# A change to a kernel

A Trainium2 kernel in raw Bass for eight cores. Each change is traced through the code before it is run; then its result is given, and at the end why.

## The inputs

From the reference program:

~~~python
D_MODEL = 1024
BATCH = 4
SEQ = 4096
DEPTH = 1
HEAD_DIM = 64
MIX_WIDTH = D_MODEL
A_WIDTH = MIX_WIDTH // 2
B_WIDTH = MIX_WIDTH - A_WIDTH
A_HEADS = A_WIDTH // HEAD_DIM
B_Q_HEADS = B_WIDTH // HEAD_DIM
B_KV_HEADS = 2
B_KV_WIDTH = B_KV_HEADS * HEAD_DIM
IN_WIDTH = 3 * A_WIDTH + B_WIDTH + 2 * B_KV_WIDTH
A_CONFIGS = ((128, 1), (512, 4), (2048, 16))
A_BLOCK = 64
B_HALF_WINDOW = 128
B_BLOCK = 128
N_GROUPS = 4
EXPERTS_PER_GROUP = 8
N_EXPERTS = N_GROUPS * EXPERTS_PER_GROUP
TOP_K = 2
D_EXPERT = D_MODEL // 2
PLE_DIM = 256
EPS = 1e-6
NEG = -1e30
kernel_name = "hybrid_dilated_swa_hiermoe_encoder"
def setup_inputs(seed: int = 0) -> dict:
    key = jax.random.key(seed)
    ks = jax.random.split(key, 20)
    f32 = jnp.float32
    def nrm(k, shape, scale):
        return jax.random.normal(k, shape, f32) * scale
    def gain(k, shape):
        return 1.0 + 0.05 * jax.random.normal(k, shape, f32)
    return {
        "x": nrm(ks[0], (BATCH, SEQ, D_MODEL), 1.0),
        "p": nrm(ks[1], (DEPTH, BATCH, SEQ, PLE_DIM), 1.0),
        "g_mix": gain(ks[2], (DEPTH, D_MODEL)),
        "w_in": nrm(ks[3], (DEPTH, D_MODEL, IN_WIDTH), D_MODEL ** -0.5),
        "sink": nrm(ks[4], (DEPTH, B_Q_HEADS), 0.5),
        "g_grp_a": gain(ks[5], (DEPTH, A_WIDTH)),
        "g_grp_b": gain(ks[6], (DEPTH, B_WIDTH)),
        "w_out": nrm(ks[7], (DEPTH, MIX_WIDTH, D_MODEL), MIX_WIDTH ** -0.5),
        "g_ffn": gain(ks[8], (DEPTH, D_MODEL)),
        "w_router_group": nrm(ks[9], (DEPTH, D_MODEL, N_GROUPS), D_MODEL ** -0.5),
        "b_router_group": nrm(ks[10], (DEPTH, N_GROUPS), 0.01),
        "w_router_expert": nrm(ks[11], (DEPTH, D_MODEL, N_EXPERTS), D_MODEL ** -0.5),
        "b_router_expert": nrm(ks[12], (DEPTH, N_EXPERTS), 0.01),
        "w_expert_gate": nrm(ks[13], (DEPTH, N_EXPERTS, D_MODEL, D_EXPERT), D_MODEL ** -0.5),
        "w_expert_up": nrm(ks[14], (DEPTH, N_EXPERTS, D_MODEL, D_EXPERT), D_MODEL ** -0.5),
        "w_expert_down": nrm(ks[15], (DEPTH, N_EXPERTS, D_EXPERT, D_MODEL), D_EXPERT ** -0.5),
        "g_ple": gain(ks[16], (DEPTH, D_MODEL)),
        "w_ple_gate": nrm(ks[17], (DEPTH, D_MODEL, D_MODEL), D_MODEL ** -0.5),
        "w_ple_proj": nrm(ks[18], (DEPTH, PLE_DIM, D_MODEL), PLE_DIM ** -0.5),
        "g_final": gain(ks[19], (D_MODEL,)),
    }
~~~

## The kernel

This version passes the check below. Parts that the changes do not touch are left out, as marked.

~~~python
import os
from contextlib import ExitStack
import numpy as np
import concourse.bass as bass
import concourse.mybir as mybir
from concourse.bass_utils import run_bass_kernel_spmd
F32 = mybir.dt.float32
BF16 = mybir.dt.bfloat16
I32 = mybir.dt.int32
U8 = mybir.dt.uint8
AF = mybir.ActivationFunctionType
ALU = mybir.AluOpType
# ... lines 13 to 16 left out
ARENA = 209920
NEXP = 32
CAP = 192
# ... lines 20 to 22 left out
class Buf:
    __slots__ = ("name", "w", "r")
    def __init__(self, name):
        self.name = name
        self.w = None
        self.r = {}
class Sched:
    ENG = ("pe", "act", "dve", "pool", "sp")
    def __init__(self, nc, stack, tag=""):
# ... lines 32 to 41 left out
        self.last = {}
        for e in ("pe", "act", "dve", "pool"):
            self.sems[e] = stack.enter_context(nc.semaphore("s_" + tag + e))
# ... lines 45 to 76 left out
    def op(self, eng, fn, reads=(), writes=()):
        waits = self._need(eng, self._deps(reads, writes))
        self.cnt[eng] += 1
        tok = (eng, self.cnt[eng])
        self.prog.append((eng, waits, fn, tok, 1))
        for b in reads:
            if b.r.get(eng, 0) < tok[1]:
                b.r[eng] = tok[1]
        for b in writes:
            b.w = tok
            b.r = {}
        return tok
    def dma(self, q, fn, reads=(), writes=(), sem=None):
        if sem is None:
# ... lines 91 to 97 left out
        self.prog.append((q, waits, fn, tok, 16))
# ... lines 99 to 105 left out
    def here(self, eng, fn, reads=()):
        waits = self._need(eng, self._deps(reads, ()))
        self.prog.append((eng, waits, fn, None, 0))
    def barrier(self, skip=()):
        toks = [(k, v) for k, v in self.cnt.items() if v > 0 and k not in skip]
        for e in self.ENG:
            waits = self._need(e, toks)
            if waits:
                self.prog.append((e, waits, None, None, 0))
# ... lines 115 to 129 left out
        while v not in self.rank[k]:
# ... lines 131 to 155 left out
class Arena:
# ... lines 157 to 159 left out
        self.top = 0
    def alloc(self, free, dtype):
        es = 4 if dtype in (F32, I32) else 2
        n = es
        for s in free:
            n *= s
        off = (self.top + 63) // 64 * 64
        assert off + n <= self.n, ("arena overflow", off + n, self.n)
        self.top = off + n
        v = self.t[:, off:off + n].bitcast(dtype)
        if len(free) == 2:
            v = v.rearrange("p (a b) -> p a b", a=free[0])
        elif len(free) == 3:
            v = v.rearrange("p (a b c) -> p a b c", a=free[0], b=free[1])
        return v
def build_nc():
    nc = bass.Bass("TRN2", target_bir_lowering=False)
    def din(name, shape):
        return nc.dram_tensor(name, list(shape), F32, kind="ExternalInput").ap()
# ... lines 179 to 198 left out
    yd = nc.dram_tensor("yd", [CAP * NEXP, 1024], F32).ap()
    xo = nc.dram_tensor("xo", [NTOK * NEXP, 1024], BF16).ap()
    yov = nc.dram_tensor("yov", [NTOK * NEXP, 1024], F32).ap()
    with ExitStack() as stack:
        S = Sched(nc, stack)
        A = Arena(nc, ARENA)
        ps = nc.alloc_psum_tensor("ps", [128, 8, 512], F32)
        b_ps = [Buf("ps%d" % i) for i in range(8)]
        def psb(i):
            return ps[:, i, :]
        def psb16(i):
            return ps[:, i, :].bitcast(BF16)
        ident_f = A.alloc((128,), F32)
        ident_b = A.alloc((128,), BF16)
# ... lines 213 to 230 left out
        before = A.alloc((128,), BF16)
# ... lines 232 to 245 left out
        b_ident, b_gall, b_gT, b_wr, b_rbias, b_esink, b_gfin = [Buf(n) for n in
# ... lines 247 to 257 left out
        S.op("pool", lambda e: e.affine_select(out=before, in_=every, pattern=[[1, 128]],
                                               compare_op=ALU.is_gt, fill=0.0, base=0, channel_multiplier=-1),
# ... lines 260 to 263 left out
        S.op("dve", lambda e: e.memset(thr[:, 0:1], float(CAP)), reads=[b_rc], writes=[b_rc])
        S.op("dve", lambda e: e.memset(mrun, 0.0), writes=[b_mrun])
        S.op("pool", lambda e: e.memset(ident_f, 0.0), writes=[b_ident])
        S.op("pool", lambda e: e.affine_select(out=ident_f, in_=ident_f, pattern=[[-1, 128]],
                                               compare_op=ALU.not_equal, fill=1.0, base=0, channel_multiplier=1),
             reads=[b_ident], writes=[b_ident])
        S.op("dve", lambda e: e.tensor_copy(out=ident_b, in_=ident_f), reads=[b_ident], writes=[b_ident])
        S.op("pool", lambda e: e.memset(gall, 0.0), writes=[b_gall])
        for i, (g, nk) in enumerate(((g_mix, 8), (g_ffn, 8), (g_ple, 8))):
# ... lines 273 to 283 left out
        S.dma("sp", lambda e: e.dma_start(out=rbias[:, 0:4], in_=b_rg.partition_broadcast(128)),
              writes=[b_rbias])
        S.dma("sp", lambda e: e.dma_start(out=rbias[:, 4:36], in_=b_re.partition_broadcast(128)),
              writes=[b_rbias])
        S.dma("sp", lambda e: e.dma_start(out=esink, in_=sink.partition_broadcast(128)),
              writes=[b_esink])
        S.op("act", lambda e: e.activation(out=esink, in_=esink, func=AF.Exp), reads=[b_esink], writes=[b_esink])
        S.op("pe", lambda e: e.transpose(out=psb(0)[:, 0:32], in_=gall[0:32, :], identity=ident_f[0:32, 0:32]),
# ... lines 292 to 297 stand in the diff
            S.op("act", lambda e: e.activation(out=tmp, in_=tmp, func=AF.Sqrt), reads=bufs, writes=bufs)
            S.op("dve", lambda e: e.reciprocal(out=out, in_=tmp), reads=bufs, writes=bufs)
        R1 = A.alloc((65536 // 2,), BF16)
        QT_A = R1[:, 0:8192].rearrange("p (a b) -> p a b", a=4)
        KT_A = R1[:, 8192:8192 + 12288].rearrange("p (a b) -> p a b", a=4)
        VT_A = R1[:, 20480:20480 + 12288].rearrange("p (a b) -> p a b", a=4)
        x1 = R1.bitcast(F32).rearrange("p (t d) -> p t d", t=16)
        r2_off = A.top
        QT_B = A.alloc((4, 2048), BF16)
        KT_B = A.alloc((2, 2176), BF16)
# ... lines 308 to 313 stand in the diff
        junk = A.alloc((1024,), BF16)
        wblk = [A.alloc((8, 768), BF16) for _ in range(2)]
        st1 = A.alloc((24, 4), F32)
        wkb = A.alloc((8, 2, 128), BF16)
        b_wkb = Buf("wkb")
        for g_ in range(2):
            for hh_ in range(2):
# ... lines 321 to 330 left out
        def load_wblk(bi):
            S.dma("pool", lambda e, bi=bi: e.dma_start(
                out=wblk[bi % 2], in_=w_in[:, 768 * bi:768 * (bi + 1)].rearrange("(k p) c -> p k c", p=128)),
                writes=[b_wblk[bi % 2]])
        load_wblk(0)
        load_wblk(1)
        gmb = gT[:, 0:8].unsqueeze(2).to_broadcast([128, 8, 128])
        for t in range(24):
# ... lines 339 to 345 left out
            S.op("dve", lambda e, t=t, s=s: e.tensor_scalar(out=xn[s], in0=xs[s], scalar1=st1[:, t, 2:3],
                                                            scalar2=None, op0=ALU.mult),
                 reads=[b_xs[s], b_st1[t]], writes=[b_xn[s]])
            pb = t % 2
            for k in range(8):
                S.op("pe", lambda e, k=k, s=s, pb=pb: e.transpose(out=psb16(pb)[:, 128 * k:128 * (k + 1)],
                                                                  in_=xn[s][:, 128 * k:128 * (k + 1)],
                                                                  identity=ident_b),
                     reads=[b_xn[s], b_ident], writes=[b_ps[pb]])
            S.op("dve", lambda e, t=t, pb=pb: e.tensor_tensor(
                out=hT[:, :, 128 * t:128 * (t + 1)],
                in0=psb16(pb).rearrange("p (k t) -> p k t", k=8), in1=gmb, op=ALU.mult),
                reads=[b_ps[pb], b_gT], writes=[b_hT[t // 4]])
        evac_rr = [0]
        def evac(out_ap, in_ap, reads, writes):
            evac_rr[0] += 1
            if evac_rr[0] % 2 == 0:
                S.op("act", lambda e: e.copy(out=out_ap, in_=in_ap), reads=reads, writes=writes)
            else:
                S.op("dve", lambda e: e.tensor_copy(out=out_ap, in_=in_ap), reads=reads, writes=writes)
        pbank = [2]
        def proj_fm(wb, lhs_fn, dst, dbuf, tok_blocks):
            for (t0, n) in tok_blocks:
                pb = pbank[0]
                pbank[0] = 2 + (pbank[0] - 2 + 1) % 6
                for k in range(8):
                    S.op("pe", lambda e, k=k, pb=pb, t0=t0, n=n: e.matmul(
                        psb(pb)[:, 0:n], lhsT=lhs_fn(k), rhs=hT[:, k, t0:t0 + n], start=(k == 0), stop=(k == 7)),
                        reads=[wb, b_hT[t0 // 512]], writes=[b_ps[pb]])
                evac(dst[:, t0:t0 + n], psb(pb)[:, 0:n], [b_ps[pb]], [dbuf])
# ... lines 376 to 379 left out
        for j in range(4):
            proj_fm(b_wblk[0], lambda k, j=j: w0[:, k, 128 * j:128 * (j + 1)], QT_A[:, j, :], b_QA, tb_own)
        for j in range(2):
            proj_fm(b_wblk[0], lambda k, j=j: w0[:, k, 512 + 128 * j:512 + 128 * (j + 1)], KT_A[:, j, :], b_KA, tb_all)
        load_wblk(2)
        for j in range(2):
            proj_fm(b_wblk[1], lambda k, j=j: w1[:, k, 128 * j:128 * (j + 1)], KT_A[:, 2 + j, :], b_KA, tb_all)
        for j in range(4):
            proj_fm(b_wblk[1], lambda k, j=j: w1[:, k, 256 + 128 * j:256 + 128 * (j + 1)], VT_A[:, j, :], b_VA, tb_all)
        for j in range(4):
            proj_fm(b_wblk[0], lambda k, j=j: w0[:, k, 128 * j:128 * (j + 1)], QT_B[:, j, :], b_QB, tb_own)
# ... lines 391 to 396 stand in the diff
            S.dma("sp", lambda e, ei=ei: e.dma_start(
                out=xd.rearrange("(p r) d -> p r d", p=128)[:, 4 * ei:4 * ei + 4, :],
                in_=junk4.unsqueeze(1).to_broadcast([128, 4, 1024])),
                reads=[b_junk4, b_fill], sem="d_fill")
        b_fill.w = ("d_fill", S.cnt["d_fill"])
        S.barrier()
        S.emit()
# ... lines 404 to 572 stand in the diff
                    S.op("pe", lambda e, pv=pv, tt=tt, t=t: e.transpose(
                        out=pv[:, tt, :], in_=a[0:65, 128 * t:128 * (t + 1)], identity=ident_f[0:65, 0:65]),
                        reads=[b_acc[acc_i], b_ident], writes=[b_ps[bk]])
                rd = rden[:, acc_i, t0:t0 + n]
                if sink_h is not None:
                    S.op("dve", lambda e, pv=pv, n=n, rd=rd: e.tensor_scalar(
                        out=rd, in0=pv[:, 0:n, 64], scalar1=esink[:, sink_h:sink_h + 1], scalar2=None, op0=ALU.add),
                        reads=[b_ps[bk], b_esink], writes=[b_rden[acc_i]])
                    S.op("dve", lambda e, rd=rd: e.reciprocal(out=rd, in_=rd), reads=[b_rden[acc_i]],
                         writes=[b_rden[acc_i]])
                else:
                    S.op("dve", lambda e, pv=pv, n=n, rd=rd: e.reciprocal(out=rd, in_=pv[:, 0:n, 64]),
                         reads=[b_ps[bk]], writes=[b_rden[acc_i]])
                S.op("dve", lambda e, pv=pv, n=n, rd=rd, t0=t0: e.tensor_tensor(
# ... lines 587 to 755 stand in the diff
            ns = len(stages)
            for i in range(n + ns - 1):
                for s_, f_ in enumerate(stages):
                    t_ = i - s_
                    if 0 <= t_ < n:
                        f_(t_)
        A.top = r2_off
        wout_b = A.alloc((8, 1024), BF16)
        xs3 = [A.alloc((1024,), F32) for _ in range(3)]
        assert A.top <= r3_off
        A.top = after_o
        mixn = [A.alloc((1024,), BF16) for _ in range(3)]
        mixT = [A.alloc((8, 128), BF16) for _ in range(2)]
        h2 = [A.alloc((1024,), F32) for _ in range(2)]
        h2f = [A.alloc((8, 128), F32) for _ in range(2)]
# ... lines 771 to 774 left out
        m_end = A.top
# ... lines 776 to 784 left out
        NSLOT = 4
        W_OFF = [(ARENA - 24576) // 64 * 64]
# ... lines 787 to 798 left out
        def load_expert(ei):
            s_ = ei % NSLOT
# ... lines 801 to 815 left out
        def a3_s0(t):
# ... lines 817 to 824 left out
            for k in range(8):
                S.op("pe", lambda e, k=k: e.transpose(
                    out=psb16(pb)[:, 128 * k:128 * (k + 1)], in_=mixn[s][:, 128 * k:128 * (k + 1)],
                    identity=ident_b), reads=[b_mixn[s], b_ident], writes=[b_ps[pb]])
        def a3_s1(t):
# ... lines 830 to 834 left out
            for hf in range(2):
                ob = 2 + (2 * t + hf) % 3
# ... lines 837 to 841 left out
        def a3_s2(t):
            s = t % 3
            for hf in range(2):
                ob = 2 + (2 * t + hf) % 3
# ... lines 846 to 852 left out
        def m1_s0(t):
# ... lines 854 to 859 left out
            for k in range(8):
                bk = 6 + k // 4
                S.op("pe", lambda e, k=k, bk=bk: e.transpose(
                    out=psb(bk)[:, 128 * (k % 4):128 * (k % 4 + 1)], in_=h2[s][:, 128 * k:128 * (k + 1)],
                    identity=ident_f), reads=[b_h2[s], b_ident], writes=[b_ps[bk]])
        def m1_s1(t):
            s = t % 2
            for hh in range(2):
                bk = 6 + hh
# ... lines 869 to 872 left out
            c0 = 36 * (t % 4)
# ... lines 874 to 978 left out
        def pipeline_back(n, stages):
            ns = len(stages)
# ... lines 981 to 985 left out
        A.top = moe_off
# ... lines 987 to 998 left out
        HC = CAP // 2
        all_xd = [b for bs in b_xd for b in bs]
        moe_al = [b_mixT[0], b_mixT[1], b_h2[0], b_h2[1], b_h2f[0], b_h2f[1], b_gffn, b_rt, b_mb, b_mbx]
        class Stage:
# ... lines 1003 to 1011 left out
            def turn_x(self, i):
                s = i % 2
                for k in range(8):
                    for j in range(2):
                        c0 = (k % 4) * CAP + HC * j
                        self.T.op("pe", lambda e, k=k, j=j, c0=c0: e.transpose(
                            out=psb16(k // 4)[:, c0:c0 + HC], in_=xtok[s][0:HC, j, 128 * k:128 * (k + 1)],
                            identity=ident_b[0:HC, 0:HC]), reads=[self.xt[s]], writes=[self.ps[k // 4]])
                for hh in range(2):
                    src = psb16(hh)[:, 0:4 * CAP].rearrange("p (k t) -> p k t", k=4)
                    dst = hT_e[s][:, 4 * hh:4 * hh + 4, :]
# ... lines 1023 to 1028 left out
            def up(self, i, sl):
                s = i % 2
                for fp in range(2):
                    gb, ub = 2 + 2 * fp, 3 + 2 * fp
                    for (bk, wt, j) in ((gb, wg_b, 0), (ub, wu_b, 1)):
                        for f in (2 * fp, 2 * fp + 1):
                            c0 = CAP * (f % 2)
# ... lines 1036 to 1047 left out
            def down(self, i, sl, dst):
                s = i % 2
                for j in range(2):
                    for hf in range(2):
                        bk = 6 + hf
# ... lines 1053 to 1076 left out
        for ei in range(NEXP):
# ... lines 1078 to 1085 left out
        A.top = W_OFF[1]
# ... lines 1087 to 1089 left out
        A.top = W_OFF[2]
# ... lines 1091 to 1120 left out
        A.top = W_OFF[3]
# ... lines 1122 to 1129 left out
        with nc.If(rounds > 1):
# ... lines 1131 to 1135 left out
            for z in range(0, NZ, 16):
                T.dma("sp", lambda e, z=z: e.dma_start(
                    out=xo.rearrange("(p r) d -> p r d", p=128)[:, z:z + 16, :],
                    in_=zb.unsqueeze(1).to_broadcast([128, 16, 1024])), reads=[q_z], sem="d_qf")
                T.dma("sp", lambda e, z=z: e.dma_start(
                    out=yov.rearrange("(p r) d -> p r d", p=128)[:, z:z + 16, :],
                    in_=oz.unsqueeze(1).to_broadcast([128, 16, 1024])), reads=[q_z], sem="d_qf")
# ... lines 1143 to 1165 left out
            with nc.Fori(0, (rounds - 1) * STEP, STEP) as r0:
                with nc.Fori(0, NEXP) as ex_:
                    ob_ps = [Buf("ps%d" % i) for i in range(8)]
                    ob = [[Buf(n + "0"), Buf(n + "1")] for n in ("xt", "ht", "hd", "sg", "yo", "yd")]
# ... lines 1170 to 1176 left out
                    rows = lambda v: v[bass.ds(ex_, 1), bass.ds(r0, CAP), :].rearrange("o r d -> (o r) d")
# ... lines 1178 to 1229 left out
        def p_s0(t):
# ... lines 1231 to 1235 left out
            for k in range(8):
                S.op("pe", lambda e, k=k: e.transpose(
                    out=psb16(pb)[:, 128 * k:128 * (k + 1)], in_=xn4[s][:, 128 * k:128 * (k + 1)],
                    identity=ident_b), reads=[b_xn4[s], b_ident], writes=[b_ps[pb]])
            tp = 2 + t % 2
            for c in range(2):
                S.op("pe", lambda e, c=c: e.transpose(
                    out=psb16(tp)[:, 128 * c:128 * (c + 1)], in_=pbf[s][:, 128 * c:128 * (c + 1)],
                    identity=ident_b), reads=[b_pbf[s], b_ident], writes=[b_ps[tp]])
# ... lines 1245 to 1344 left out
~~~

## The check

Each version is built for the chip and then run in the instruction-level simulator with its race detector on. The run must end, and the outputs must be finite and agree with the reference within bounds. A version can fail by a data race, a semaphore race, a deadlock, NaN or inf, wrong values, a read of memory that it has not written, or a refusal by the build. The simulator fills memory that was never written with NaN and refuses most reads of bytes that still belong to an earlier tile.

## Change 1, to the kernel above

~~~diff
--- before.py
+++ after.py
@@ -292,6 +292,14 @@
              reads=[b_gall, b_ident], writes=[b_ps[0]])
         S.op("dve", lambda e: e.tensor_copy(out=gT, in_=psb(0)[:, 0:32]), reads=[b_ps[0]], writes=[b_gT])
         base = A.top
+        TAB_OFF = ARENA - 12288
+        keep = A.top
+        A.top = TAB_OFF
+        TA = A.alloc((12, 256), BF16)
+        TB = A.alloc((8, 384), BF16)
+        A.top = keep
+        b_tab = Buf("tab")
+        CFG = ((128, 1), (512, 4), (2048, 16))
         def rstd_ops(ssq, tmp, out, n, bufs):
             S.op("dve", lambda e: e.tensor_scalar(out=tmp, in0=ssq, scalar1=1.0 / n, scalar2=EPS,
                                                   op0=ALU.mult, op1=ALU.add), reads=bufs, writes=bufs)
@@ -308,6 +316,23 @@
         VT_B = A.alloc((2176,), BF16)
         r3_off = A.top
         b_QA, b_KA, b_VA, b_QB, b_KB, b_VB = [Buf(n) for n in ("QA", "KA", "VA", "QB", "KB", "VB")]
+        tmpf = R1.bitcast(F32)
+        for T_, W_, half, exps in ((TA, 256, 64, range(-8, 4)), (TB, 384, 128, range(-1, -9, -1))):
+            ti = tmpf[:, 0:W_].bitcast(I32)
+            ta, tb_, tc = [tmpf[:, 512 * i:512 * i + W_] for i in (1, 2, 3)]
+            S.op("pool", lambda e, ti=ti, W_=W_, half=half: e.iota(ti, pattern=[[-1, W_]], base=half,
+                                                                  channel_multiplier=1), writes=[b_QA])
+            S.op("dve", lambda e, ta=ta, ti=ti: e.tensor_copy(out=ta, in_=ti), reads=[b_QA], writes=[b_QA])
+            S.op("dve", lambda e, ta=ta, tb_=tb_: e.tensor_scalar(out=tb_, in0=ta, scalar1=-1.0, scalar2=None,
+                                                                  op0=ALU.mult), reads=[b_QA], writes=[b_QA])
+            S.op("dve", lambda e, ta=ta, tb_=tb_: e.tensor_max(out=ta, in0=ta, in1=tb_), reads=[b_QA], writes=[b_QA])
+            S.op("dve", lambda e, ta=ta, tc=tc, half=half: e.tensor_scalar(
+                out=tc, in0=ta, scalar1=float(half) + 0.5, scalar2=-131072.0, op0=ALU.is_gt, op1=ALU.mult),
+                reads=[b_QA], writes=[b_QA])
+            for i_, x_ in enumerate(exps):
+                S.op("dve", lambda e, T_=T_, i_=i_, x_=x_, ta=ta, tc=tc: e.scalar_tensor_tensor(
+                    out=T_[:, i_, :], in0=ta, scalar=-8.0 * 2.0 ** x_, in1=tc, op0=ALU.mult, op1=ALU.add),
+                    reads=[b_QA], writes=[b_QA, b_tab])
         hT = A.alloc((8, NLOC), BF16)
         xs = [A.alloc((1024,), F32) for _ in range(2)]
         xn = [A.alloc((1024,), BF16) for _ in range(2)]
@@ -391,6 +416,7 @@
         for g in range(2):
             proj_fm(b_wkb, lambda k, g=g: wkb[:, k, g, :], KT_B[:, g, :], b_KB, tb_b)
         proj_fm(b_wblk[0], lambda k: w0[:, k, 640:768], VT_B, b_VB, tb_b)
+        assert A.top <= TAB_OFF
         b_fill = Buf("fill")
         S.op("dve", lambda e: e.memset(junk4, 0.0), writes=[b_junk4])
         for ei in range(CAP * NEXP // 512):
@@ -404,169 +430,82 @@
         A.top = r3_off
         o_tm = A.alloc((16, 1024), BF16)
         after_o = A.top
-        WA = A.alloc((24, 256), BF16)
-        WB = A.alloc((8, 384), BF16)
         Vc = [A.alloc((32, 2, 65), BF16) for _ in range(2)]
         acc = [A.alloc((2048,), F32) for _ in range(2)]
-        NEB = 4
-        Eb = [A.alloc((512,), F32) for _ in range(NEB)]
-        PT = [A.alloc((512,), BF16) for _ in range(NEB)]
-        trel_i = A.alloc((128,), I32)
-        trel = A.alloc((128,), F32)
-        aabs = A.alloc((128,), F32)
-        amask = A.alloc((128,), F32)
-        etmp = [A.alloc((128,), F32) for _ in range(2)]
+        NPT = 10
+        PT = [A.alloc((2, 512), BF16) for _ in range(NPT)]
         rden = A.alloc((2, 16), F32)
+        assert A.top <= TAB_OFF, A.top
         b_o = [Buf("o%d" % t) for t in range(16)]
-        b_WA, b_WB = Buf("WA"), Buf("WB")
         b_Vc = [Buf("Vc0"), Buf("Vc1")]
         b_acc = [Buf("acc0"), Buf("acc1")]
-        b_E = [Buf("E%d" % i) for i in range(NEB)]
-        b_PT = [Buf("PT%d" % i) for i in range(NEB)]
-        b_trel, b_aabs, b_amask = Buf("trel"), Buf("aabs"), Buf("amask")
-        b_etmp = [Buf("etmp0"), Buf("etmp1")]
+        b_PT = [Buf("PT%d" % i) for i in range(NPT)]
         b_rden = [Buf("rden0"), Buf("rden1")]
-        S.op("pool", lambda e: e.iota(trel_i, pattern=[[1, 128]], base=0, channel_multiplier=-1), writes=[b_trel])
-        S.op("dve", lambda e: e.tensor_copy(out=trel, in_=trel_i), reads=[b_trel], writes=[b_trel])
         S.op("pool", lambda e: e.memset(Vc[0][:, :, :, 64:65], 1.0), writes=[b_Vc[0]])
         S.op("pool", lambda e: e.memset(Vc[1][:, :, :, 64:65], 1.0), writes=[b_Vc[1]])
-        wcount = [0]
-        aab, amk, b_ab = {}, {}, {}
-        for off, half in ((64, 64), (-64, 64), (128, 128), (0, 128), (-128, 128)):
-            aab[off] = A.alloc((128,), F32)
-            amk[off] = A.alloc((128,), F32)
-            b_ab[off] = Buf("ab%d" % off)
-            S.op("dve", lambda e, off=off: e.tensor_scalar(out=etmp[0], in0=trel, scalar1=float(off), scalar2=None,
-                                                           op0=ALU.add),
-                 reads=[b_trel], writes=[b_etmp[0]])
-            S.op("dve", lambda e: e.tensor_scalar(out=etmp[1], in0=etmp[0], scalar1=-1.0, scalar2=None,
-                                                  op0=ALU.mult),
-                 reads=[b_etmp[0]], writes=[b_etmp[1]])
-            S.op("dve", lambda e, off=off: e.tensor_max(out=aab[off], in0=etmp[0], in1=etmp[1]),
-                 reads=[b_etmp[0], b_etmp[1]], writes=[b_ab[off]])
-            S.op("dve", lambda e, off=off, half=half: e.tensor_single_scalar(
-                out=amk[off], in_=aab[off], scalar=float(half) + 0.5, op=ALU.is_le),
-                reads=[b_ab[off]], writes=[b_ab[off]])
-        def gen_entries(off, entries):
-            for (ns, out_ap, wbuf) in entries:
-                i = wcount[0] % 2
-                wcount[0] += 1
-                S.op("act", lambda e, ns=ns, i=i: e.activation(out=etmp[i], in_=aab[off], func=AF.Exp,
-                                                               scale=float(ns)),
-                     reads=[b_ab[off]], writes=[b_etmp[i]])
-                S.op("dve", lambda e, i=i, out_ap=out_ap: e.tensor_tensor(out=out_ap, in0=etmp[i], in1=amk[off],
-                                                                          op=ALU.mult),
-                     reads=[b_etmp[i], b_ab[off]], writes=[wbuf])
-        CFG = ((128, 1), (512, 4), (2048, 16))
-        slopes = [2.0 ** (-(h + 1)) for h in range(8)]
-        b_WAp = [Buf("WAp%d" % i) for i in range(4)]
-        def gen_pair_tables(jp):
-            for part, off in ((0, 64), (1, -64)):
-                ent = []
-                for c, (_, d) in enumerate(CFG):
-                    for h in (2 * jp, 2 * jp + 1):
-                        ent.append((-slopes[h] * d, WA[:, c * 8 + h, 128 * part:128 * (part + 1)], b_WAp[jp]))
-                gen_entries(off, ent)
-        def gen_b_tables():
-            for part, off in ((0, 128), (1, 0), (2, -128)):
-                gen_entries(off, [(-slopes[h], WB[:, h, 128 * part:128 * (part + 1)], b_WB) for h in range(8)])
-        gen_pair_tables(0)
-        rot = {"st": 0, "e": 0, "pt": 0, "ot": 0}
-        pending = []
-        ST_BANKS = (0, 1, 2, 3)
         OT_BANKS = (4, 5)
-        VTR_BANK = 6
-        EP_BANKS = (6, 7, 6)
-        SKEW = 2
-        def submit(front, back):
-            front()
-            if len(pending) >= SKEW:
-                pending.pop(0)()
-            pending.append(back)
-        def flush():
-            while pending:
-                for bk_ in pending.pop(0):
-                    bk_()
-        jobq = {0: [], 1: []}
-        cur_q = [None]
-        def run_job(blocks, actmul, segs, evac_fn, Kb, Qb, Vb, accb):
-            st_ = {}
-            def assign():
-                st_["sb"] = ST_BANKS[rot["st"] % len(ST_BANKS)]
-                rot["st"] += 1
-                st_["ei"] = rot["e"] % NEB
-                rot["e"] += 1
-                st_["pi"] = rot["pt"] % NEB
-                rot["pt"] += 1
-            def qk():
-                sb = st_["sb"]
-                return [(lambda c0=c0, w=w, nk=nk, kt_ap=kt_ap, q_ap=q_ap: S.op(
-                    "pe", lambda e: e.matmul(psb(sb)[0:nk, c0:c0 + w], lhsT=kt_ap, rhs=q_ap, start=True, stop=True),
-                    reads=[Kb, Qb], writes=[b_ps[sb]])) for (c0, w, nk, kt_ap, q_ap) in blocks]
-            def rest():
-                sb, ei, pi = st_["sb"], st_["ei"], st_["pi"]
-                for (rows, vf, w_ap, wbuf) in actmul:
-                    S.op("act", lambda e, rows=rows, vf=vf: e.activation(
-                        out=vf(Eb[ei])[0:rows], in_=vf(psb(sb))[0:rows], func=AF.Exp, scale=0.125),
-                        reads=[b_ps[sb]], writes=[b_E[ei]])
-                for (rows, vf, w_ap, wbuf) in actmul:
-                    S.op("dve", lambda e, rows=rows, vf=vf, w_ap=w_ap: e.tensor_tensor(
-                        out=vf(PT[pi])[0:rows], in0=vf(Eb[ei])[0:rows], in1=w_ap[0:rows], op=ALU.mult),
-                        reads=[b_E[ei], wbuf], writes=[b_PT[pi]])
-            def back():
-                pi = st_["pi"]
+        EP_BANKS = (6, 7)
+        rot = {"st": 0, "pt": 0, "ot": 0, "ep": 0}
+        def next_ep():
+            rot["ep"] += 1
+            return EP_BANKS[rot["ep"] % 2]
+        def unit_front(u):
+            sb = 2 * (rot["st"] % 2)
+            rot["st"] += 1
+            pi = rot["pt"] % NPT
+            rot["pt"] += 1
+            u["pi"] = pi
+            nk, regs, Kb, Qb = u["nk"], u["regs"], u["Kb"], u["Qb"]
+            w = regs[-1][0] + regs[-1][1]
+            uni = len(set((r_[1], r_[4]) for r_ in regs)) == 1
+            for e_ in range(2):
+                tab = u["tab"][e_]
+                if uni:
+                    n, wr_, bo = len(regs), regs[0][1], regs[0][4]
+                    S.op("pe", lambda e, e_=e_, tab=tab: e.matmul(
+                        psb(sb + e_)[0:nk, 0:w].rearrange("p (n w) -> p n w", n=n), lhsT=ident_b[0:nk, 0:nk],
+                        rhs=tab[0:nk, bo:bo + wr_].unsqueeze(1).to_broadcast([nk, n, wr_]), start=True, stop=False),
+                        reads=[b_tab, b_ident], writes=[b_ps[sb + e_]])
+                else:
+                    for (c0, wr_, kt, qa, bo) in regs:
+                        S.op("pe", lambda e, e_=e_, tab=tab, c0=c0, wr_=wr_, bo=bo: e.matmul(
+                            psb(sb + e_)[0:nk, c0:c0 + wr_], lhsT=ident_b[0:nk, 0:nk],
+                            rhs=tab[0:nk, bo:bo + wr_], start=(c0 == 0), stop=False),
+                            reads=[b_tab, b_ident], writes=[b_ps[sb + e_]])
+            for (c0, wr_, kt, qa, bo) in regs:
+                for e_ in range(2):
+                    S.op("pe", lambda e, e_=e_, c0=c0, wr_=wr_, kt=kt, qa=qa: e.matmul(
+                        psb(sb + e_)[0:nk, c0:c0 + wr_], lhsT=kt(e_), rhs=qa(e_), start=False,
+                        stop=(c0 == regs[-1][0])),
+                        reads=[Kb, Qb], writes=[b_ps[sb + e_]])
+            S.op("act", lambda e: e.activation(
+                out=PT[pi][0:nk, :, 0:w], in_=ps[0:nk, sb:sb + 2, 0:w], func=AF.Exp, scale=0.125),
+                reads=[b_ps[sb], b_ps[sb + 1]], writes=[b_PT[pi]])
+        def unit_pv(pv):
+            obs = []
+            for e_ in range(2):
                 ob = OT_BANKS[rot["ot"] % 2]
                 rot["ot"] += 1
-                for (ocol, w, parts) in segs:
-                    for n_i, (nk, lhsT_ap, pc0) in enumerate(parts):
-                        S.op("pe", lambda e, ocol=ocol, w=w, nk=nk, lhsT_ap=lhsT_ap, pc0=pc0, n_i=n_i,
-                             last=(n_i == len(parts) - 1): e.matmul(
-                            psb(ob)[0:65, ocol:ocol + w], lhsT=lhsT_ap, rhs=PT[pi][0:nk, pc0:pc0 + w],
-                            start=(n_i == 0), stop=last),
-                            reads=[b_PT[pi], Vb], writes=[b_ps[ob]])
-                out_ap, in_ap, is_add = evac_fn(psb(ob))
-                if is_add:
-                    S.op("dve", lambda e: e.tensor_tensor(out=out_ap, in0=out_ap, in1=in_ap, op=ALU.add),
-                         reads=[b_ps[ob], accb], writes=[accb])
+                obs.append(ob)
+                for i_, (oc, w, u, pc, vt) in enumerate(pv["mm"]):
+                    pi, nk = u["pi"], u["nk"]
+                    first, last = i_ == 0, i_ == len(pv["mm"]) - 1
+                    S.op("pe", lambda e, e_=e_, ob=ob, oc=oc, w=w, pi=pi, nk=nk, pc=pc, vt=vt, first=first,
+                         last=last: e.matmul(
+                        psb(ob)[0:65, oc:oc + w], lhsT=vt(e_, nk), rhs=PT[pi][0:nk, e_, pc:pc + w],
+                        start=first, stop=last),
+                        reads=[b_PT[pi], pv["Vb"]], writes=[b_ps[ob]])
+                dst, src = pv["dst"](acc[e_][0:65]), pv["src"](psb(ob)[0:65])
+                if pv["add"]:
+                    S.op("dve", lambda e, dst=dst, src=src: e.tensor_tensor(out=dst, in0=dst, in1=src, op=ALU.add),
+                         reads=[b_ps[ob], b_acc[e_]], writes=[b_acc[e_]])
                 else:
-                    S.op("dve", lambda e: e.tensor_copy(out=out_ap, in_=in_ap), reads=[b_ps[ob]], writes=[accb])
-            job = (assign, qk, rest, back)
-            if cur_q[0] is None:
-                emit_group([job])
-            else:
-                jobq[cur_q[0]].append(job)
-        def emit_group(jobs):
-            for j in jobs:
-                j[0]()
-            qks = [j[1]() for j in jobs]
-            for i in range(max(len(q) for q in qks)):
-                for q in qks:
-                    if i < len(q):
-                        q[i]()
-            for j in jobs:
-                j[2]()
-            if len(pending) >= 1:
-                for bk_ in pending.pop(0):
-                    bk_()
-            pending.append([j[3] for j in jobs])
-        def emit_pairs():
-            n0, n1 = len(jobq[0]), len(jobq[1])
-            for i in range(max(n0, n1)):
-                grp = []
-                if i < n0:
-                    grp.append(jobq[0][i])
-                if i < n1:
-                    grp.append(jobq[1][i])
-                emit_group(grp)
-            jobq[0], jobq[1] = [], []
-            cur_q[0] = None
-        def flat(v):
-            return v
+                    S.op("dve", lambda e, dst=dst, src=src: e.tensor_copy(out=dst, in_=src),
+                         reads=[b_ps[ob]], writes=[b_acc[e_]])
         def epilogue(acc_i, ch0, sink_h):
             a = acc[acc_i]
-            groups = ((0, 7), (7, 7), (14, 2))
-            for gi, (t0, n) in enumerate(groups):
-                bk = EP_BANKS[gi]
+            for t0, n in ((0, 7), (7, 7), (14, 2)):
+                bk = next_ep()
                 pv = psb(bk)[:, 0:455].rearrange("p (t c) -> p t c", c=65)
                 for tt in range(n):
                     t = t0 + tt
@@ -587,169 +526,156 @@
                     out=o_tm[:, t0:t0 + n, ch0:ch0 + 64], in0=pv[:, 0:n, 0:64],
                     in1=rd.unsqueeze(2).to_broadcast([128, n, 64]), op=ALU.mult),
                     reads=[b_ps[bk], b_rden[acc_i]], writes=[b_o[t] for t in range(t0, t0 + n)])
-        vrot = [0]
-        def build_v(src_fn, tiles, vbuf_i, nheads_cols):
-            vb = Vc[vbuf_i]
-            i = 0
-            while i < len(tiles):
-                grp = tiles[i:i + 8]
-                for s_, (tidx, nk, src) in enumerate(grp):
-                    S.op("pe", lambda e, s_=s_, nk=nk, src=src: e.transpose(
-                        out=psb16(VTR_BANK)[0:nk, 128 * s_:128 * (s_ + 1)], in_=src, identity=ident_b),
-                        reads=[src_fn, b_ident], writes=[b_ps[VTR_BANK]])
-                t0 = grp[0][0]
-                n = len(grp)
-                S.op("act", lambda e, t0=t0, n=n: e.copy(
-                    out=vb[:, t0:t0 + n, :, 0:64],
-                    in_=psb16(VTR_BANK)[:, 0:128 * n].rearrange("p (t h c) -> p t h c", t=n, h=2)),
-                    reads=[b_ps[VTR_BANK]], writes=[b_Vc[vbuf_i]])
-                i += 8
+        def v_batch(src_buf, grp, vi):
+            bk = next_ep()
+            for s_, (tidx, nk, src) in enumerate(grp):
+                S.op("pe", lambda e, s_=s_, nk=nk, src=src: e.transpose(
+                    out=psb16(bk)[0:nk, 128 * s_:128 * (s_ + 1)], in_=src, identity=ident_b),
+                    reads=[src_buf, b_ident], writes=[b_ps[bk]])
+            t0, n = grp[0][0], len(grp)
+            nk = grp[0][1]
+            S.op("dve", lambda e: e.tensor_copy(
+                out=Vc[vi][0:nk, t0:t0 + n, :, 0:64],
+                in_=psb16(bk)[0:nk, 0:128 * n].rearrange("p (t h c) -> p t h c", t=n, h=2)),
+                reads=[b_ps[bk]], writes=[b_Vc[vi]])
         def dil(ap2, d):
             return ap2.rearrange("p (u d) -> p d u", d=d)
-        def e3(n, w):
-            return lambda tl: tl[:, 0:n * w].rearrange("p (n w) -> p n w", n=n)
-        vsel = [0]
+        groups = []
         for jj in range(4):
-            if jj + 1 < 4:
-                gen_pair_tables(jj + 1)
-            if jj == 2:
-                gen_b_tables()
-            b_WA = b_WAp[jj]
             for c, (_, d) in enumerate(CFG):
                 N = NTOK // d // 128
-                nt = N + 1
-                vi = vsel[0] % 2
-                vsel[0] += 1
+                vi = len(groups) % 2
                 vsrc = dil(VT_A[:, jj, :], d)
-                tiles = []
-                for r in range(d):
-                    for j in range(nt):
-                        nk = 64 if (d == 16 and j == 1) else 128
-                        tiles.append((r * nt + j, nk, vsrc[:, r, 128 * j:128 * j + nk]))
-                build_v(b_VA, tiles, vi, 2)
-                vb = Vc[vi]
-                for e_ in range(2):
-                    cur_q[0] = e_
-                    h = 2 * jj + e_
-                    pr = slice(64 * e_, 64 * e_ + 64)
-                    qd = dil(QT_A[pr, jj, :], d)
-                    kd = dil(KT_A[pr, jj, :], d)
-                    accv = dil(acc[e_][0:65, :], d)
-                    hc = c * 8 + h
-                    Wfull = WA[:, hc, :]
-                    is_add = (c > 0)
-                    nkL = 64 if d == 16 else 128
-                    def ktile(r, j, nk=128):
-                        return kd[:, r, 128 * j:128 * j + nk]
-                    def vt(r, j, nk=128):
-                        return vb[0:nk, r * nt + j, e_, :]
-                    for r0 in range(0, d, 8):
-                        n = min(8, d - r0)
-                        blocks, segs = [], []
-                        for rr in range(n):
-                            r = r0 + rr
-                            blocks.append((64 * rr, 64, 128, ktile(r, 0), qd[:, r, 0:64]))
-                            segs.append((64 * rr, 64, [(128, vt(r, 0), 64 * rr)]))
-                        am = [(128, e3(n, 64), Wfull[:, 192:256].unsqueeze(1).to_broadcast([128, n, 64]), b_WA)]
-                        run_job(blocks, am, segs,
-                                lambda ot, r0=r0, n=n, accv=accv, is_add=is_add: (
-                                    accv[:, r0:r0 + n, 0:64], e3(n, 64)(ot)[0:65], is_add),
-                                b_KA, b_QA, b_Vc[vi], b_acc[e_])
-                    full = list(range(1, N))
+                if d == 16:
+                    vid = lambda r, j: 16 * j + r
+                    tiles = [(vid(r, j), 64 if j else 128, vsrc[:, r, 128 * j:128 * j + (64 if j else 128)])
+                             for j in range(2) for r in range(16)]
+                else:
+                    vid = lambda r, j, N=N: r * (N + 1) + j
+                    tiles = [(vid(r, j), 128, vsrc[:, r, 128 * j:128 * j + 128])
+                             for r in range(d) for j in range(N + 1)]
+                vb_ = [(b_VA, tiles[i:i + 8], vi) for i in range(0, len(tiles), 8)]
+                qd, kd = dil(QT_A[:, jj, :], d), dil(KT_A[:, jj, :], d)
+                tabs = [TA[:, 2 * c + 7 - (2 * jj + e_), :] for e_ in range(2)]
+                def reg(c0, w, r, j, q0, bo, nk=128, qd=qd, kd=kd):
+                    return (c0, w, lambda e_: kd[64 * e_:64 * e_ + 64, r, 128 * j:128 * j + nk],
+                            lambda e_: qd[64 * e_:64 * e_ + 64, r, q0:q0 + w], bo)
+                def vt(r, j, vid=vid, vi=vi):
+                    return lambda e_, nk: Vc[vi][0:nk, vid(r, j), e_, :]
+                def unit(regs, nk=128, tabs=tabs):
+                    return {"regs": regs, "nk": nk, "tab": tabs, "Kb": b_KA, "Qb": b_QA, "pv": []}
+                def pvs(mm, dst, src, c=c, vi=vi):
+                    return {"mm": mm, "dst": dst, "src": src, "add": c > 0, "Vb": b_Vc[vi]}
+                units = []
+                if d == 16:
+                    for hb in range(2):
+                        ub = unit([reg(64 * i, 64, 8 * hb + i, 1, 64, 0, 64) for i in range(8)], 64)
+                        units.append(ub)
+                        for q4 in range(2):
+                            r0 = 8 * hb + 4 * q4
+                            ua = unit([reg(128 * i, 128, r0 + i, 0, 0, 64) for i in range(4)])
+                            units.append(ua)
+                            mm = []
+                            for i in range(4):
+                                mm.append((128 * i, 128, ua, 128 * i, vt(r0 + i, 0)))
+                                mm.append((128 * i + 64, 64, ub, 64 * (4 * q4 + i), vt(r0 + i, 1)))
+                            ua["pv"].append(pvs(
+                                mm, lambda a, r0=r0: dil(a, 16)[:, r0:r0 + 4, :],
+                                lambda o: o.rearrange("p (n w) -> p n w", n=4)))
+                else:
                     for r in range(d):
-                        ii = 0
-                        while ii + 1 < len(full):
-                            i0 = full[ii]
-                            blocks, segs = [], []
-                            for sgi in range(2):
-                                i_ = i0 + sgi
-                                q_ap = qd[:, r, 128 * i_ - 64:128 * i_ + 64]
-                                blocks.append((256 * sgi, 128, 128, ktile(r, i_ - 1), q_ap))
-                                blocks.append((256 * sgi + 128, 128, 128, ktile(r, i_), q_ap))
-                                segs.append((128 * sgi, 128, [(128, vt(r, i_ - 1), 256 * sgi),
-                                                              (128, vt(r, i_), 256 * sgi + 128)]))
-                            am = [(128, e3(2, 256), Wfull.unsqueeze(1).to_broadcast([128, 2, 256]), b_WA)]
-                            run_job(blocks, am, segs,
-                                    lambda ot, r=r, i0=i0, accv=accv, is_add=is_add: (
-                                        accv[:, r:r + 1, 128 * i0 - 64:128 * i0 + 192], e3(1, 256)(ot)[0:65],
-                                        is_add),
-                                    b_KA, b_QA, b_Vc[vi], b_acc[e_])
-                            ii += 2
-                    if len(full) % 2 == 1:
-                        i_ = full[-1]
-                        for r0 in range(0, d, 2):
-                            n = min(2, d - r0)
-                            blocks, segs = [], []
-                            for rr in range(n):
-                                r = r0 + rr
-                                q_ap = qd[:, r, 128 * i_ - 64:128 * i_ + 64]
-                                blocks.append((256 * rr, 128, 128, ktile(r, i_ - 1), q_ap))
-                                blocks.append((256 * rr + 128, 128, 128, ktile(r, i_), q_ap))
-                                segs.append((128 * rr, 128, [(128, vt(r, i_ - 1), 256 * rr),
-                                                             (128, vt(r, i_), 256 * rr + 128)]))
-                            am = [(128, e3(n, 256), Wfull.unsqueeze(1).to_broadcast([128, n, 256]), b_WA)]
-                            run_job(blocks, am, segs,
-                                    lambda ot, r0=r0, n=n, i_=i_, accv=accv, is_add=is_add: (
-                                        accv[:, r0:r0 + n, 128 * i_ - 64:128 * i_ + 64], e3(n, 128)(ot)[0:65],
-                                        is_add),
-                                    b_KA, b_QA, b_Vc[vi], b_acc[e_])
-                    for r0 in range(0, d, 4):
-                        n = min(4, d - r0)
-                        blocks, segs = [], []
-                        for rr in range(n):
-                            r = r0 + rr
-                            q_ap = qd[:, r, 128 * N - 64:128 * N]
-                            blocks.append((128 * rr, 64, 128, ktile(r, N - 1), q_ap))
-                            blocks.append((128 * rr + 64, 64, nkL, ktile(r, N, nkL), q_ap))
-                            segs.append((64 * rr, 64, [(128, vt(r, N - 1), 128 * rr),
-                                                        (nkL, vt(r, N, nkL), 128 * rr + 64)]))
-                        def vprev(tl, n=n):
-                            return tl[:, 0:128 * n].rearrange("p (n a w) -> p n a w", n=n, a=2)[:, :, 0, :]
-                        def vcur(tl, n=n):
-                            return tl[:, 0:128 * n].rearrange("p (n a w) -> p n a w", n=n, a=2)[:, :, 1, :]
-                        am = [(128, vprev, Wfull[:, 0:64].unsqueeze(1).to_broadcast([128, n, 64]), b_WA),
-                              (nkL, vcur, Wfull[:, 128:192].unsqueeze(1).to_broadcast([128, n, 64]), b_WA)]
-                        run_job(blocks, am, segs,
-                                lambda ot, r0=r0, n=n, N=N, accv=accv, is_add=is_add: (
-                                    accv[:, r0:r0 + n, 128 * N - 64:128 * N], e3(n, 64)(ot)[0:65], is_add),
-                                b_KA, b_QA, b_Vc[vi], b_acc[e_])
-                emit_pairs()
-            flush()
-            for e_ in range(2):
-                epilogue(e_, 64 * (2 * jj + e_), None)
-            if jj == 3:
-                for t in range(16):
+                        ue = unit([reg(0, 192, r, 0, 0, 64), reg(192, 192, r, N - 1, 128 * N - 192, 0),
+                                   reg(384, 64, r, N, 128 * N - 64, 0)])
+                        units.append(ue)
+                        loc = {0: (ue, 0, 0), N - 1: (ue, 192, 128 * N - 192), N: (ue, 384, 128 * N - 64)}
+                        for j in range(1, N - 1, 2):
+                            um = unit([reg(0, 256, r, j, 128 * j - 64, 0), reg(256, 256, r, j + 1, 128 * j + 64, 0)])
+                            units.append(um)
+                            loc[j], loc[j + 1] = (um, 0, 128 * j - 64), (um, 256, 128 * j + 64)
+                            for b in range(N // 4):
+                                if j + 1 == min(4 * b + 4, N - 2):
+                                    mm = []
+                                    for par in (0, 1):
+                                        for jt in range(4 * b - 1, 4 * b + 5):
+                                            if jt % 2 != par or jt < 0:
+                                                continue
+                                            lo = max(512 * b, 128 * jt - 64, 0)
+                                            hi = min(512 * b + 512, 128 * jt + 192)
+                                            uu, uc, uq = loc[jt]
+                                            mm.append((lo - 512 * b, hi - lo, uu, uc + lo - uq, vt(r, jt)))
+                                    um["pv"].append(pvs(
+                                        mm, lambda a, r=r, b=b, d=d: dil(a, d)[:, r, 512 * b:512 * b + 512],
+                                        lambda o: o))
+                groups.append({"units": units, "v": vb_, "ep": [(e_, 64 * (2 * jj + e_), None) for e_ in range(2)]
+                               if c == 2 else []})
+        vi = len(groups) % 2
+        tiles = [(j, 128, VT_B[:, 128 * j:128 * (j + 1)]) for j in range(17)]
+        for hp in range(4):
+            g = hp // 2
+            def breg(c0, w, j, q0, bo, hp=hp, g=g):
+                return (c0, w, lambda e_: KT_B[64 * e_:64 * e_ + 64, g, 128 * j:128 * j + 128],
+                        lambda e_: QT_B[64 * e_:64 * e_ + 64, hp, q0:q0 + w], bo)
+            def vt(j, vi=vi, g=g):
+                return lambda e_, nk: Vc[vi][0:nk, j, g, :]
+            units, loc = [], {}
+            for j in range(16):
+                if j == 0:
+                    regs = [breg(0, 256, 0, 0, 128)]
+                elif j == 15:
+                    regs = [breg(0, 256, 15, 1792, 0), breg(256, 128, 16, 1920, 0)]
+                else:
+                    regs = [breg(0, 384, j, 128 * (j - 1), 0)]
+                u = {"regs": regs, "nk": 128, "tab": [TB[:, 2 * hp + e_, :] for e_ in range(2)],
+                     "Kb": b_KB, "Qb": b_QB, "pv": []}
+                units.append(u)
+                loc[j] = (u, 0, max(0, 128 * (j - 1)))
+                if j == 15:
+                    loc[16] = (u, 256, 1920)
+                for b in range(4):
+                    if j == min(4 * b + 4, 15):
+                        mm = []
+                        for jt in (4 * b + 1, 4 * b + 4, 4 * b - 1, 4 * b, 4 * b + 2, 4 * b + 3):
+                            if jt < 0:
+                                continue
+                            lo = max(512 * b, 128 * (jt - 1))
+                            hi = min(512 * b + 512, 128 * (jt + 2))
+                            uu, uc, uq = loc[jt]
+                            mm.append((lo - 512 * b, hi - lo, uu, uc + lo - uq, vt(jt)))
+                        u["pv"].append({"mm": mm, "dst": lambda a, b=b: a[:, 512 * b:512 * b + 512],
+                                        "src": lambda o: o, "add": False, "Vb": b_Vc[vi]})
+            groups.append({"units": units,
+                           "v": [(b_VB, tiles[i:i + 8], vi) for i in range(0, 17, 8)] if hp == 0 else [],
+                           "ep": [(e_, 512 + 64 * (2 * hp + e_), 2 * hp + e_) for e_ in range(2)]})
+        for args in groups[0]["v"]:
+            v_batch(*args)
+        lag, eps, sq = [], [], []
+        for gi, gr in enumerate(groups):
+            nv = list(groups[gi + 1]["v"]) if gi + 1 < len(groups) else []
+            for ui, u in enumerate(gr["units"]):
+                unit_front(u)
+                lag.append(u)
+                if len(lag) > 2:
+                    for pv in lag.pop(0)["pv"]:
+                        unit_pv(pv)
+                if ui >= 1 and eps:
+                    epilogue(*eps.pop(0))
+                    if not eps and gi == 12:
+                        sq = list(range(16))
+                elif ui >= 2 and nv:
+                    v_batch(*nv.pop(0))
+                elif sq:
+                    t = sq.pop(0)
                     S.op("act", lambda e, t=t: e.activation(
                         out=junk3, in_=o_tm[:, t, 0:512], func=AF.Square, accum_out=st3[:, 0, t:t + 1]),
                         reads=[b_o[t]], writes=[b_junk3, b_st3])
-        vi = vsel[0] % 2
-        vsel[0] += 1
-        tiles = [(j, 128, VT_B[:, 128 * j:128 * (j + 1)]) for j in range(17)]
-        build_v(b_VB, tiles, vi, 2)
-        vb = Vc[vi]
-        for h in range(8):
-            jj, e_, g = h // 2, h % 2, h // 4
-            cur_q[0] = e_
-            pr = slice(64 * e_, 64 * e_ + 64)
-            ai = h % 2
-            for i_ in range(16):
-                jlo, jhi = max(0, i_ - 1), min(16, i_ + 1)
-                nb = jhi - jlo + 1
-                q_ap = QT_B[pr, jj, 128 * i_:128 * (i_ + 1)]
-                blocks, parts = [], []
-                for bi, j in enumerate(range(jlo, jhi + 1)):
-                    blocks.append((128 * bi, 128, 128, KT_B[pr, g, 128 * j:128 * (j + 1)], q_ap))
-                    parts.append((128, vb[:, j, g, :], 128 * bi))
-                wo = 128 * (jlo - i_ + 1)
-                am = [(128, (lambda tl, nb=nb: tl[:, 0:128 * nb]), WB[:, h, wo:wo + 128 * nb], b_WB)]
-                run_job(blocks, am, [(0, 128, parts)],
-                        lambda ot, i_=i_, ai=ai: (acc[ai][0:65, 128 * i_:128 * (i_ + 1)], ot[0:65, 0:128], False),
-                        b_KB, b_QB, b_Vc[vi], b_acc[ai])
-            if e_ == 1:
-                emit_pairs()
-                flush()
-                epilogue(0, 512 + 64 * (h - 1), h - 1)
-                epilogue(1, 512 + 64 * h, h)
+            assert not nv and not eps
+            eps = list(gr["ep"])
+        while lag:
+            for pv in lag.pop(0)["pv"]:
+                unit_pv(pv)
+        for a_ in eps:
+            epilogue(*a_)
+        assert not sq
         S.barrier()
         S.emit()
         def pipeline(n, stages):
~~~

### Trace

1. Diff in order.
 - Hunk 1: `TA` (12,256) and `TB` (8,384), BF16, placed at `TAB_OFF`; `b_tab`; `CFG` moved up.
 - Hunk 2: iota, abs and mask built in `R1` under `b_QA`, result in `TA`/`TB`.
 - Hunk 3: `assert A.top <= TAB_OFF`.
 - Hunk 4: WA/WB/Eb and the masks go; `PT` becomes 10 x (2,512); score banks are the pairs 0-1 and 2-3, output banks 4, 5, other banks 6, 7; `unit_front`, `unit_pv`, `next_ep`.
 - Hunk 5: `v_batch`, groups of units, a driver with a lag of two units, delayed epilogues, `sq`.

2. Table space. 209920-12288 = 197632, a multiple of 64. TA is 12·256·2 = 6144 bytes and TB 8·384·2 = 6144, so the end is exactly 209920. It fits.

3. Does phase 1 reach the tables? After `base`: R1 65536, QT_B 16384, KT_B 8704, VT_B 4352, sum 94976. Then hT 49152, xs 8192, xn 4096, junk 2048, wblk 24576, st1 384, wkb 4096: 187520 in all, so base must be at most 10112. The old phase 2 held 94976 + o_tm 32768 + WA/WB 18432 + Vc 16640 + acc 16384 + Eb 8192 + PT 4096 + six 512-byte tiles 3072 + rden 128 + ten aab/amk tiles 5120 = 199808. It passed under 209920, so base is at most 10112. The assertion holds unless lines 321 to 330, left out, allocate something. New phase 2: 94976+32768+16640+16384+20480+128 = 181376, plus 10112 = 191488, below 197632.

4. Scratch in `R1`. The last float is 3·512+384 = 1920, or 7680 bytes, inside QT_A (16384 bytes). QT_A is first written by `evac(... [dbuf])` with `b_QA`, which follows the last DVE token. The second iota, on Pool, also names `b_QA`. The first read, `tensor_copy` of `ti`, follows the iota that writes it. Ordered by the buffer.

5. Table values. iota gives half+p-col. With q = 128j-64+col and k = 128j+p, |q-k| = |64+p-col|. For B, q = 128(j-1)+col gives |128+p-col|. After the 0.125 scale the slope is 2^x. A needs x = 2c-(h+1), index 2c+7-h, which is `2 * c + 7 - (2 * jj + e_)`, range 0 to 11. B has index h, x = -1-h. Distances up to 128 times powers of two are exact in BF16. A masked entry gives about exp(-16384) = 0, finite.

6. Score accumulation. The uniform case: one identity matmul covers columns 0..w with start=True, and each QK matmul then adds with start=False. The non-uniform `ue` has (0,192), (192,192), (384,64): only c0=0 starts, which clears the bank's bits. The other table matmuls meet clear bits and overwrite, as the Trainium skill's PSUM page describes for `has_written`. The Exp reads w=448, all of it written. nk=64 clears and uses quadrants 0 and 1 only. Widths: 8·64, 4·128 and 2·256 are each 512, one bank.

7. Is there late binding? The uniform lambda does not bind `wr_` and `bo`, and the later `for (c0, wr_, kt, qa, bo) in regs` rebinds both before emit. `uni` means every region has the same pair, so the value does not change. `sb`, `pi` and `w` are not rebound, and `n` is rebound only to the same value. `reg`, `vt`, `breg` and the dst lambdas take defaults or parameters.

8. Row tiles. In `ub`, table e_=1 (rows 0-63) and QK e_=1 (rows 64-127) both write bank sb+1. Could they be in the bank together? The skill's PSUM page warns of different row tiles in one bank. Between them stands QK e_=0, which uses rows 0-63 and so follows the table's stream, and the TensorE page has matmuls start and complete in program order. QK e_=1 starts after QK e_=0 starts. Overlap is confined to a drain tail at most; a small doubt remains.

9. Operands. Exp reads `ps[0:nk, sb:sb+2, 0:w]`, two banks in one instruction, which the advanced-details page allows. It names both bank buffers. The table's rhs is a step-0 moving operand in BF16 against a BF16 identity. `v_batch` is a DVE read of BF16 PSUM written to SBUF, legal; PSUM writes are by PE only.

10. A-side PV, d=1, N=16. Triggers are j+1 = 4, 8, 12, 14. b=0: even 0..192, 192..448, 448..512 cover the bank; odd 64..320 and 320..512 then add. b=3: even 1536..1728, 1728..1984, 1984..2048; odd 1536..1600, 1600..1856, 1856..2048. loc[15] = (ue,192,1856) and loc[16] = (ue,384,1984) agree with the regions. d=4, N=4: j=1 triggers b=0 at min(4,2)=2, with tiles 0, 3, 4 in ue. d=16: (128i,128) overwrites, (128i+64,64) adds. No matmul meets mixed bits. All outputs are 65 rows, so the cleared quadrants are the ones used.

11. B-side PV. jt=4b+1 starts columns 0..384 and 4b+4 covers 384..512; the rest add. b=3 uses tile 16 at q 1920, PT column 256. b=0 drops jt=-1, and loc[1] has uq=0. Correct.

12. PT lifetime. With `len(lag) > 2`, unit i's PV comes at unit i+2. In d=1, ue is unit 0 and the last um unit 7, whose PV is emitted at unit 9. Slot 0 returns at unit 10. Exactly ten slots suffice, and `writes=[b_PT[pi]]` waits for the PV reads already recorded.

13. Vc reuse. Group g's last PV comes at ui=1 of g+1; batches into that parity start at ui>=2. Counts: c=0 has 8 units, epilogues at 1 and 2 (none in the first group), 3 batches after; c=1 has 4 batches at 2..5; c=2 has 6 units, 3 batches at 2..4. So `assert not nv and not eps` holds. B uses Vc[0], group 11 uses Vc[1]. For d=16 vid = 16j+r, so each batch of eight has one nk and consecutive slots.

14. acc reuse. Epilogues at ui=1, 2 follow the last PV. The next group's first overwriting PV comes at unit 4 (A) or 6 (B). c=0 overwrites all 2048 columns, then c=1 and 2 add. The buffers close the waits.

15. `sq`: 16 entries start after group 11's epilogues; 13 go at ui 3..15 of group 12, one at ui=0 of group 13, two at 3 and 4. `assert not sq` holds.

16. Removed blocks carried their waits in their own buffers; nothing later reads WA, Eb or trel. The slot 0 expert weights overlap the tables, but their `load_expert` is defined after the `S.barrier()` that ends phase 2.

17. Weighing. No fault was found. The riskiest new access is the reuse of ue's PT slot at distance ten, closed by `NPT = 10` with the pop at `len(lag) > 2`. Next come the unseen phase 1 allocations and the row tile tail of step 8. The version is expected to pass.

Verdict before the run: it passes the check (chance of passing: 86 in 100).

### Result

The version failed with a data race.

~~~text
PsumBankConflict: PSUM bank conflict (core 0): PE WRITE(ps) and the earlier PE WRITE(ps) both use PSUM bank 1, partitions 0-31, and nothing orders them: the earlier instruction is PE instruction #1226 and engine PE is only synchronized with PE instructions through #1208. PSUM collision: two Tensor Engine matmuls from different row tiles (stationary operands at SBUF partitions 0 and 64, tiling mode 64x64) write the same PSUM bank quadrant (partitions 0-63 and 0-63) without ordering. The PE array runs different row tiles of one tiling mode concurrently; on trn2 this is NRT error 1004 (PSUM_COLLISION) at 4 or more fp32 columns per matmul and silently wrong sums at 1-2 columns.
Prior Instruction I-2425 :  PE Matmult out=[dt.float32@ps_set+512:[[4096, 64], [1, 512]]] in=[dt.bfloat16@arena_set+101376:[[104960, 64], [0, 8], [1, 64]], dt.bfloat16@arena_set+256:[[104960, 64], [1, 64]]] start_tensor_calc=True stop_tensor_calc=False tile_size=(64, 64) tile_position=(0, 0) 
Current Instruction I-2427 :  PE Matmult out=[dt.float32@ps_set+512:[[4096, 64], [1, 64]]] in=[dt.bfloat16@arena_set+6722816:[[104960, 64], [16, 64]], dt.bfloat16@arena_set+6732032:[[104960, 64], [16, 64]]] start_tensor_calc=False stop_tensor_calc=False tile_size=(64, 64) tile_position=(64, 0) 
~~~

## Trying a fix

Step 8 names this fault and wrongly discounts it. I-2425 is the `ub` table matmul for `e_=1`, position (0, 0); I-2427 is its QK matmul, position (64, 0). Both are 64x64 in bank 1. A full-height table matmul leaves that tiling mode while giving the same rows.

~~~diff
--- before.py
+++ after.py
@@ -464,12 +464,12 @@
                     n, wr_, bo = len(regs), regs[0][1], regs[0][4]
                     S.op("pe", lambda e, e_=e_, tab=tab: e.matmul(
-                        psb(sb + e_)[0:nk, 0:w].rearrange("p (n w) -> p n w", n=n), lhsT=ident_b[0:nk, 0:nk],
-                        rhs=tab[0:nk, bo:bo + wr_].unsqueeze(1).to_broadcast([nk, n, wr_]), start=True, stop=False),
+                        psb(sb + e_)[0:nk, 0:w].rearrange("p (n w) -> p n w", n=n), lhsT=ident_b[:, 0:nk],
+                        rhs=tab[:, bo:bo + wr_].unsqueeze(1).to_broadcast([128, n, wr_]), start=True, stop=False),
                         reads=[b_tab, b_ident], writes=[b_ps[sb + e_]])
                 else:
                     for (c0, wr_, kt, qa, bo) in regs:
                         S.op("pe", lambda e, e_=e_, tab=tab, c0=c0, wr_=wr_, bo=bo: e.matmul(
-                            psb(sb + e_)[0:nk, c0:c0 + wr_], lhsT=ident_b[0:nk, 0:nk],
-                            rhs=tab[0:nk, bo:bo + wr_], start=(c0 == 0), stop=False),
+                            psb(sb + e_)[0:nk, c0:c0 + wr_], lhsT=ident_b[:, 0:nk],
+                            rhs=tab[:, bo:bo + wr_], start=(c0 == 0), stop=False),
                             reads=[b_tab, b_ident], writes=[b_ps[sb + e_]])
             for (c0, wr_, kt, qa, bo) in regs:
~~~

With 128 contraction rows the table matmul spans every row tile, as the units with `nk` 128 already did before the stop. Identity rows 64 to 127 are zero in columns 0 to 63, and the table is finite there, so the sums do not change. Output, bits and space stay the same. The remaining risks are how the detector treats 128-row against 64-row modes at `nk` 64, and a later fault not yet reached. Chance of passing: 85 in 100.

The patched version passed the check.

The run confirms that with all 128 rows in the table matmuls the check passes; the patched version was not run on a chip. The patch cures the fault, because the pair no longer forms two row tiles of one tiling mode. It keeps the whole change, but the short units' table matmuls now take the full height of the array. The second edit, in the `else` branch, changes nothing: every unit with unequal regions has `nk` 128.

## Why change 1 failed

The Trainium skill's PSUM page gives the deciding rule: different row tiles of one tiling mode may not write one bank and quadrant at once, and software has to order them. Before the change each score bank took matmuls from one `pr` only, so one bank never met two row tiles. The page measures error 1004 at four or more columns; another matmul on rows 0 to 63 stands between the two, and whether they overlap on a chip is not run.

The trace in hindsight. Step 8 went wrong. It named the exact pair, "table e_=1 (rows 0-63) and QK e_=1 (rows 64-127) both write bank sb+1", then let it go because matmuls start and complete in program order. That order does not keep two row tiles apart: the TensorE page has tiles starting about 4 ns apart and running together. The step conceded an overlap in the drain tail, yet no line closed it, and it took the `e_` = 0 matmul between them as ordering.

The printed code showed the fault: `lhsT=ident_b[0:nk, 0:nk]` keeps to the low rows, and `ub` passes 64 as `nk`, while `kd[64 * e_:64 * e_ + 64, r, 128 * j:128 * j + nk]` starts at row 64 for `e_` = 1.

Step 17 then wrote that no fault was found, ranked PT reuse as the riskiest access and left the row tile tail as a lesser doubt. The byte totals of step 3, the PT distance of step 12 and the 16 entries of step 15 recount correctly. The patched version leaves all of them as they were.

To carry over. When a change makes two matmuls write one PSUM bank and quadrant, accumulating or not, compare the start partition and row count of their stationary operands for every size the code uses. Different row tiles of one tiling mode are not ordered merely by program order or by a matmul placed between them.
